# A change to a kernel

A Trainium2 kernel in raw Bass. Each change is traced through the code before it is run; then its result is given, and at the end why.

## The inputs

From the reference program:

~~~python
D_MODEL = 1024
BATCH = 1
SEQ = 256
DEPTH = 2
N_MIXERS = 2
N_A_LAYERS = (DEPTH + 1) // 2
N_B_LAYERS = DEPTH // 2
Q_BLOCK = 128
SB_HEADS = 16
SB_HEAD_DIM = D_MODEL // SB_HEADS
DSA_HEADS = 16
DSA_LATENT = 128
DSA_V_DIM = D_MODEL // DSA_HEADS
IDX_HEADS = 8
IDX_DIM = 64
TOPK_MAX = 256
DSA_IN = DSA_HEADS * DSA_LATENT + DSA_LATENT + IDX_HEADS * IDX_DIM + IDX_DIM + IDX_HEADS
NUM_BUCKETS = 32
MAX_DISTANCE = 128
FFN_DIM = 2816
CONV_W = 3
RMS_EPS = 1e-6
NEG = -1e30
DEPTH_2 = 1
MIX_WIDTH = D_MODEL
ATTN_HEAD_DIM = 64
ATTN_WIDTH = MIX_WIDTH // 2
ATTN_HEADS = ATTN_WIDTH // ATTN_HEAD_DIM
ATTN_KV_HEADS = ATTN_HEADS // 4
ATTN_KV_WIDTH = ATTN_KV_HEADS * ATTN_HEAD_DIM
WINDOW = 128
ATTN_BLOCK = 128
HGRN_KEY_DIM = 128
HGRN_WIDTH = MIX_WIDTH - ATTN_WIDTH
HGRN_HEADS = HGRN_WIDTH // HGRN_KEY_DIM
HGRN_VAL_DIM = HGRN_WIDTH // HGRN_HEADS
HGRN_KEY_WIDTH = HGRN_HEADS * HGRN_KEY_DIM
CHUNK = 64
IN_COLS = sum(IN_SPLITS)
CONV_WIDTH = 3
N_MOD = 6
EPS = 1e-6
def setup_inputs(seed=0):
    out = dict(first_inputs(seed))
    for name, value in second_inputs(seed + 1).items():
        if name != "x":
            out[name + "_2"] = value
    return out
def setup_inputs(seed=0):
    import zlib
    import numpy as np
    out = dict(_drawn_inputs(seed))
    spreads = {}
    factors = {'ada_b': 3.166,
     'norm_mix': 2.838,
     'dsa_q_norm': 8.0,
     'dsa_k_norm': 8.0,
     'ffn_conv_b': 8.0,
     'mix_norm_g_2': 4.412,
     'b_in_2': 4.715,
     'attn_sinks_2': 64.0,
     'attn_out_g_2': 27.07,
     'hgrn_lb_logits_2': 8.0,
     'hgrn_out_g_2': 8.0,
     'ffn_norm_g_2': 3.934,
     'conv_b_2': 22.126}
    for name, (base, spread) in spreads.items():
        noise = np.random.default_rng([zlib.crc32(name.encode()), seed]).standard_normal(out[name].shape)
        drawn = base * np.exp(spread * noise) if base else spread * noise
        out[name] = __import__('jax').numpy.asarray(drawn.astype(out[name].dtype))
    for name, factor in factors.items():
        out[name] = (out[name] * factor).astype(out[name].dtype)
    return out
~~~

## The kernel

This version passes the check below. Parts that the changes do not touch are left out, as marked.

~~~python
from contextlib import ExitStack
import numpy as np
import concourse.bass as bass
from concourse import mybir
F32 = mybir.dt.float32
BF16 = mybir.dt.bfloat16
I32 = mybir.dt.int32
ACT = mybir.ActivationFunctionType
ALU = mybir.AluOpType
AXX = mybir.AxisListType.X
T = 256
D = 1024
P = 128
KC = D // P
# ... lines 15 to 34 left out
HH = 4
LEVELS = (128, 64, 32, 16, 8, 4, 0)
# ... lines 37 to 48 left out
class Count:
    def __init__(self, by=1):
        self.by, self.n = by, 0
    def next(self, k=1):
        self.n += k
        return self.value()
    def value(self, ago=0):
        return self.by * (self.n - ago)
# ... lines 57 to 63 left out
def build(nc, A, out):
    es = ExitStack()
    with es:
# ... lines 67 to 74 left out
        ada_slot = [sb(f"ada_slot{k}", [P, D]) for k in range(KC)]
# ... lines 76 to 82 left out
        ada_acc = sb("ada_acc", [P, NMOD * D])
# ... lines 84 to 117 left out
        fm = sb("fm", [P, 6, T])
        kn = sb("kn", [P, T])
        gqk = sb("gqk", [P, 1])
        vals = ada_acc[:, H * T:H * T + 2 * D].rearrange("p (t n) -> p t n", t=2)
# ... lines 122 to 135 left out
        hq, hf, hg, hgi, hk, hb = (ada_acc[:, n * D:(n + 1) * D] for n in range(6))
# ... lines 137 to 141 left out
        decay = (hf, bias0_flat[:, 0:D], bias0_flat[:, D:2 * D])
        decayed = ada_slot
        fm_flat = fm.rearrange("p c t -> p (c t)")
        score, cross = fm_flat[:, 0:D], fm_flat[:, D:D + HH * P]
# ... lines 146 to 156 left out
        PS = es.enter_context(nc.psum_tensor("PS", [P, 8, 512], F32))
        unit_full = [sem(f"unit_full{u}") for u in range(4)]
        unit_read = [sem(f"unit_read{u}") for u in range(4)]
# ... lines 160 to 293 left out
        def _(sp):
            bk = Book(sems)
            def slot_free(s):
                c = bk(f"slot_used{s}")
                if c.n:
                    sp.wait_ge(slot_used[s], c.value())
# ... lines 300 to 302 left out
            def load_ada(l, n, ks=range(KC)):
                for k in ks:
                    c = bk(f"ada_used{k}")
                    if c.n:
                        sp.wait_ge(ada_used[k], c.value())
                    c.next()
                    sp.dma_start(ada_slot[k][:, :], ada_w[l][k * P:(k + 1) * P, bass.ds(n * D, D)])\
# ... lines 310 to 338 left out
            def load_qkv(i, which=range(3)):
                for s in which:
                    at = sb_slot(i, s)
                    slot_free(at)
                    load(at, slot[at][:, :, :], kslab(sb_w_in)[:, :, bass.ds(i * SLAB + s * D, SLAB)])
# ... lines 344 to 409 left out
            sp.dma_start(final_g[:, :], bass.AP(tensor=g.tensor, offset=g.offset, ap=[[0, P], [1, D]])).then_inc(final_loaded, 16)
# ... lines 411 to 471 left out
        def _(pe):
            bk = Book(sems)
            mm = pe.matmul
            def fill(u):
                c = bk(f"unit_full{u}")
                if c.n:
                    pe.wait_ge(unit_read[u], c.value())
# ... lines 479 to 481 left out
            def was_read(u, ago=0):
                pe.wait_ge(unit_read[u], bk(f"unit_full{u}").value(ago))
            def mods(v, u):
                c = bk("mods_full")
                if c.n:
                    pe.wait_ge(mods_read, c.value())
                c.next()
                pe.wait_ge(ada_used[KC - 1], bk(f"ada_used{KC - 1}").next(2))
                for i in range(2):
                    acc = ada_acc[:, (v + i) * D:(v + i + 1) * D].rearrange("p (c j) -> p c j", c=KC)
                    for n in range(4):
                        last = mm(PS[32 * n:32 * n + 32, 2 * u + i, T:2 * T], ones[:, 0:32], acc[:, :, 32 * n:32 * n + 32],
                                  start=True, stop=True, skip_group_check=True)
                last.then_inc(mods_full, 1)
            def shift_mods():
                bk("mods_full").next()
                pe.wait_ge(ada_used[KC - 1], bk(f"ada_used{KC - 1}").next())
                acc = ada_acc[:, 0:D].rearrange("p (c j) -> p c j", c=KC)
                for n in range(4):
                    last = mm(PS[32 * n:32 * n + 32, 7, T:2 * T], ones[:, 0:32], acc[:, :, 32 * n:32 * n + 32],
                              start=True, stop=True, skip_group_check=True)
                last.then_inc(mods_full, 1)
            def shift_products():
                pe.wait_ge(shift_ready, 1)
                for s in range(2):
                    for k in range(KC):
                        q = k % 4
                        last = mm(PS[32 * q:32 * q + 32, 4 + s, 0:SLAB], mod[:, k:k + 1].to_broadcast([P, 32]), slot[s][:, k, :],
# ... lines 510 to 513 left out
                for s in range(2):
                    pe.wait_ge(rows_ready, s + 1)
                    for m in range(2):
                        last = mm(PS[:, 2 * s + m, 0:T], shift_rows[:, s, m * P:(m + 1) * P],
# ... lines 518 to 521 left out
            def mods_taken():
                pe.wait_ge(mods_read, bk("mods_full").value())
            def norm(parts, bank=4, free_slot=None):
                for c in range(KC):
# ... lines 526 to 528 left out
                    last = mm(PS[32 * q:32 * q + 32, bank, 0:T], ones[:, 0:32], hT[:, c, :], start=c < 4, stop=c >= 4,
# ... lines 530 to 533 left out
            def norm_total(bank=4):
                pe.wait_ge(part_ready, bk("part_ready").next())
                mm(PS[:, bank, 0:T], quarter[:, :], part_sum[:, :], start=True, stop=True).then_inc(stat_full, 1)
            def h_wait():
                pe.wait_ge(h_ready, bk("h_ready").next(KC))
            def project_unshifted(bank, s, m, by_chunk=False):
                for k in range(KC):
                    if by_chunk:
                        pe.wait_ge(scaled_ready, k + 1)
                    mm(PS[:, bank, 0:T], slot[s][:, k, m * P:(m + 1) * P], oT[:, k, :], start=k == 0, stop=False)
            def project(bank, s, m, x, first_frees=None, half=0, by_chunk=False):
                for k in range(KC):
                    if by_chunk:
                        pe.wait_ge(h_ready, bk("h_ready").next())
                    last = mm(PS[:, bank, half * T:half * T + T], slot[s][:, k, m * P:(m + 1) * P], x[:, k, :],
# ... lines 549 to 552 left out
            def project_raw(bank, s, m, first_frees=None, by_chunk=False, total=None, n=P):
                for k in range(KC):
# ... lines 555 to 558 left out
                    last = mm(PS[0:n, bank, 0:T + 1], slot[s][:, k, m * P:m * P + n], xg[:, k, 0:T + 1],
# ... lines 560 to 565 left out
            def out_products(l, n, chunks, frees=None):
                half = second(l, n)
                for m in range(2):
                    for k in chunks:
                        last = mm(PS[:, 2 * OUT_UNITS[l][n] + m, half * T:half * T + T], slot[OUT_SLOTS[l][n]][:, k, m * P:(m + 1) * P],
# ... lines 571 to 592 left out
            def ffn(l):
# ... lines 594 to 600 left out
                def down(j_odd, g, start=False, stop=False, first_frees=None):
# ... lines 602 to 606 left out
                    for c in range(KC):
                        last = mm(PS[:, c // 2, (c % 2) * T:(c % 2) * T + T],
                                  w[:, j_odd * D + c * P:j_odd * D + (c + 1) * P], act[:, j_odd, :],
# ... lines 610 to 673 left out
            for k in range(KC):
                pe.wait_ge(ada_loaded[k], 16)
                acc = ada_slot[k].rearrange("p (c j) -> p c j", c=KC)
                for n in range(4):
                    last = mm(PS[32 * n:32 * n + 32, 6, T:2 * T], cond[:, k:k + 1].to_broadcast([P, 32]),
# ... lines 679 to 695 left out
            def sb_value(i):
# ... lines 697 to 699 left out
                for tt in range(2):
                    for k in range(KC):
                        if i == 0 and tt == 0:
                            pe.wait_ge(h_ready, bk("h_ready").next())
                        last = mm(PS[:, 2 + tt, 0:SLAB], hT[:, k, tt * P:(tt + 1) * P], slot[s][:, k, :],
# ... lines 705 to 708 left out
            def sb_scores(i):
# ... lines 710 to 712 left out
                for m in range(2):
                    fill(2 + m)
                    for lo_t, hi_t, lo_k in ((0, T, 0), (T, T + P, P)):
                        for e in range(2):
                            b, lo = 4 + 2 * m + e, 64 * e
                            last = mm(PS[:, b, lo_t:hi_t], kT[lo:lo + 64, m, lo_k:lo_k + P], qT[lo:lo + 64, m, lo_k:T],
# ... lines 719 to 721 left out
                    for e in range(2):
                        b = 4 + 2 * m + e
                        diagonal = PS[:, b, :].rearrange("p (x t) -> p x t", x=4)[:, 0:3:2, :]
                        last = mm(diagonal, ident_b[:, :], strict_b[:, :].unsqueeze(1).to_broadcast([P, 2, P]),
                                  start=False, stop=True, skip_group_check=True)
                    last.then_inc(unit_full[2 + m], 1)
            def sb_suffix(frees):
                for m in range(2):
                    fill(2 + m)
                    for e in range(2):
                        b, h = 4 + 2 * m + e, 2 * m + e
                        first = mm(PS[:, b, 0:T + P], neg_tri[:, :], esp[:, h, 0:T + P], start=False, stop=False,
# ... lines 734 to 736 left out
                        last = mm(PS[:, b, P:T], neg_ones[:, :], esp[:, h, T:T + P], start=False, stop=True,
                                  skip_group_check=True)
                    last.then_inc(unit_full[2 + m], 1)
            def sb_mix(u=0):
                fill(u)
                for m in range(2):
                    if u == 0:
                        was_read(2 + m)
                    for lo_p, hi_p, lo_t, tt in ((0, T, 0, 0), (T, T + P, P, 1)):
                        for e in range(2):
                            h, lo = 2 * m + e, 64 * e
                            last = mm(PS[lo:lo + 64, 2 * u + m, lo_t:T], vtok[:, tt, h * 64:h * 64 + 64],
# ... lines 749 to 811 left out
            def values(tt):
                fill(0)
                for g in range(2):
                    last = mm(PS[:, g, :], fm[:, 0, tt * P:(tt + 1) * P], uv_w[:, 8 * g:8 * g + 8, :], start=True, stop=True)
                last.then_inc(unit_full[0], 1)
            def index(pair):
                u = 1 + 2 * (pair % 2)
                fill(u)
                for t_lo, t_hi, k_hi, at in ((0, P, P, 0), (P, T, T, P)):
                    for e in range(2):
                        lo = 64 * e
                        last = mm(PS[:, 2 * u + e, at:at + k_hi], fm[lo:lo + 64, 1 + pair, t_lo:t_hi],
# ... lines 824 to 840 left out
            mm(PS[:, 4, 0:T], ones[:, :], k_sq[:, :], start=True, stop=True).then_inc(unit_full[2], 1)
# ... lines 842 to 850 left out
            def scores(p):
# ... lines 852 to 859 left out
                for e in range(2):
                    mm(PS[:, 4 + e, 0:P], qh[:, b, e, 0:P], kn[:, 0:P], start=True, stop=True, skip_group_check=True)
                    last = mm(PS[:, 4 + e, P:384], qh[:, b, e, P:T], kn[:, :], start=False, stop=True, skip_group_check=True)
                last.then_inc(unit_full[2], 1)
            def query_sums(p):
# ... lines 865 to 868 left out
                for e in range(2):
                    for tt in range(2):
                        at = 32 * (2 * e + tt)
                        last = mm(PS[at:at + 32, 2 if p == 1 else 3, 0:P], ones[:, 0:32],
# ... lines 873 to 888 left out
            def mix(p):
# ... lines 890 to 894 left out
                for tt, t_lo, p_lo, p_hi in ((0, 0, 0, T), (1, P, T, 384)):
                    for e in range(2):
                        lo = 64 * e
                        last = mm(PS[lo:lo + 64, 2, t_lo:T], vals[:, tt, p * P + lo:p * P + lo + 64],
# ... lines 899 to 936 left out
            mixer_begin()
            pe.wait_ge(band_ready, 1)
            def pair(s, u, frees, by_chunk=False):
                arrived(s)
                fill(u)
                project(2 * u, s, 0, hT, first_frees=frees, by_chunk=by_chunk)
                project(2 * u + 1, s, 1, hT).then_inc(unit_full[u], 1)
            def tokens(s, u, frees):
                arrived(s)
                fill(u)
                for tt in range(2):
                    for k in range(KC):
                        last = mm(PS[:, 2 * u + tt, 0:SLAB], hT[:, k, tt * P:(tt + 1) * P], slot[s][:, k, :],
                                  start=k == 0, stop=k == KC - 1)
                        if tt == 0 and k == 0 and frees is not None:
                            last.then_inc(slot_used[frees], 1)
                last.then_inc(unit_full[u], 1)
            def window_keys(frees):
                arrived(0)
                fill(1)
                project(2, 0, 0, hT, first_frees=frees)
                for tt in range(2):
                    for k in range(KC):
                        last = mm(PS[:, 3, tt * P:(tt + 1) * P], hT[:, k, tt * P:(tt + 1) * P], slot[0][:, k, P:2 * P],
                                  start=k == 0, stop=k == KC - 1)
                last.then_inc(unit_full[1], 1)
            def window_scores(kv, frees):
                for m in range(2):
                    fill(2 + m)
                    for lo_t, hi_t, q_lo, hi_k in ((0, P, 0, P), (P, 384, P, T)):
                        for e in range(2):
                            b, lo = 4 + 2 * m + e, 64 * e
                            last = mm(PS[:, b, lo_t:hi_t], qT[lo:lo + 64, m, q_lo:q_lo + P], kT[lo:lo + 64, kv, 0:hi_k],
                                      start=q_lo == 0, stop=False, skip_group_check=True)
                            if frees is not None:
                                last.then_inc(slot_used[frees], 1)
                                frees = None
                    for e in range(2):
                        last = mm(PS[:, 4 + 2 * m + e, 0:384], ident_b[:, :], band_b[:, :], start=False, stop=True,
                                  skip_group_check=True)
                    last.then_inc(unit_full[2 + m], 1)
            def window_turn(frees):
                for m in range(2):
                    pe.wait_ge(p_ready, bk("p_ready").next())
                    fill(2 + m)
                    for e in range(2):
                        for n in range(3):
                            last = pe.transpose(PS[:, 4 + 2 * m + e, n * P:(n + 1) * P],
                                                esp[:, 2 * m + e, n * P:(n + 1) * P], ident[:, :])
                            if frees is not None:
                                last.then_inc(slot_used[frees], 1)
                                frees = None
                    last.then_inc(unit_full[2 + m], 1)
            def window_mix(kv, u, frees=None):
                was_read(2)
                was_read(3)
                fill(u)
                for m in range(2):
                    for lo_p, hi_p, lo_t, tt in ((0, T, 0, 0), (T, 384, P, 1)):
                        for e in range(2):
                            lo = 64 * e
                            last = mm(PS[lo:lo + 64, 2 * u + m, lo_t:T], vtok[:, tt, kv * 64:kv * 64 + 64],
                                      prob[:, 2 * m + e, lo_p:hi_p], start=tt == 0, stop=tt == 1, skip_group_check=True)
                            if frees is not None:
                                last.then_inc(slot_used[frees], 1)
                                frees = None
                last.then_inc(unit_full[u], 1)
            def level(n, u):
                size = LEVELS[n]
                pe.wait_ge(decayed_ready, n + 1)
                fill(u)
                for h in range(HH):
                    if size == P:
                        last = mm(PS[:, 2 * u, h * P:(h + 1) * P], decayed[n][:, h * T:h * T + P],
                                  decayed[n][:, h * T + P:h * T + T], start=True, stop=True)
                        continue
                    for tt in range(2):
                        lo = h * T + tt * P
                        k, q = (decayed[n], decayed[n] if size else decayed[n + 1])
                        if size == P // 2:
# ... lines 1017 to 1022 stand in the diff
            pair(4, 1, 3, by_chunk=True)
            pair(5, 0, 4)
            window_keys(5)
            pair(1, 0, 0)
            pair(2, 1, 1)
            mods_taken()
            was_read(0)
            window_scores(0, 2)
            pair(3, 0, None)
            tokens(4, 1, 3)
            window_turn(4)
            tokens(5, 0, None)
            window_mix(0, 1, 5)
            window_scores(1, None)
            pair(0, 0, None)
            pair(1, 1, 0)
            window_turn(1)
            level(0, 0)
            level(1, 1)
            window_mix(1, 2)
            level(2, 0)
            level(3, 3)
            pe.wait_ge(attn_squared, 1)
            fill(2)
            for c in range(4):
                last = mm(PS[:, 4, 0:T], ones[:, :], attn_sq[:, c, :], start=c == 0, stop=c == 3)
            last.then_inc(unit_full[2], 1)
            level(4, 1)
            level(5, 0)
            level(6, 1)
            pe.wait_ge(attn_scaled, 1)
            out_start(2, 0, 4)
            was_read(0)
            fill(1)
            for h in range(HH):
                o = PS[:, 2 + h // 2, (h % 2) * T:(h % 2) * T + T]
                v0, v1 = hgi[:, h * P:(h + 1) * P], hgi[:, HH * P + h * P:HH * P + (h + 1) * P]
                mm(o[:, 0:P], v0, score[:, h * P:(h + 1) * P], start=True, stop=True)
                mm(o[:, P:T], v1, score[:, (HH + h) * P:(HH + h + 1) * P], start=True, stop=False)
                last = mm(o[:, P:T], v0, cross[:, h * P:(h + 1) * P], start=False, stop=True)
            last.then_inc(unit_full[1], 1)
            out_start(2, 1, 4)
            was_read(1)
            fill(2)
            for h in range(HH):
                last = mm(PS[:, 4 + h // 2, (h % 2) * T:(h % 2) * T + T], ones[:, :], sq_flat[:, h * T:(h + 1) * T],
                          start=True, stop=True)
            last.then_inc(unit_full[2], 1)
            out_start(2, 2, 4)
            out_start(2, 3, 4)
            pe.wait_ge(mixed_ready, 1)
            out_projection(2, started=(4, 4, 4, 4))
            ffn(2)
            fill(2)
            fill(3)
            for c in range(KC):
                pe.wait_ge(x_turned, c + 1)
                for tt in range(2):
                    last = pe.transpose(PS[:, 4 + 2 * tt + c // 4, (c % 4) * P:(c % 4) * P + P],
                                        xT[:, c, tt * P:(tt + 1) * P], ident[:, :])
                    if c % 4 == 3:
                        last.then_inc(unit_full[2 + tt], 1)
        @block.scalar
        def _(act_e):
            bk = Book(sems)
            def full(u):
                act_e.wait_ge(unit_full[u], bk(f"unit_full{u}").next())
            def skip(u, k=1):
                bk(f"unit_full{u}").next(k)
            def link(ins):
                ins.then_inc(act_step, 1)
                act_e.wait_ge(act_step, bk("act_step").next())
            def root(dst, ps):
                full(2)
                link(act_e.activation(dst, ps, ACT.Ln, bias=eps_col[:, :]))
                act_e.activation(dst, dst, ACT.Exp, scale=-0.5).then_inc(unit_read[2], 1)
            def norm_root(bank):
                act_e.preload_act_table(ACT.Ln)
                act_e.wait_ge(stat_full, bk("stat_full").next())
                link(act_e.activation(rstd[:, :], PS[:, bank, 0:T], ACT.Ln, bias=eps_col[:, :]))
# ... lines 1103 to 1108 left out
            def squares(c, k):
                act_e.activation(hT[:, c:c + k, :], xT[:, c:c + k, :], ACT.Square, scale=D ** -0.5).then_inc(sq_ready, 1)
            def norm_raw(units):
                act_e.wait_ge(gain_ready, bk("gain_ready").next())
                for n in range(4):
                    if not (n and units[n - 1] == units[n]):
                        skip(units[n])
                        act_e.wait_ge(unit_read[units[n]], bk(f"unit_full{units[n]}").value())
# ... lines 1117 to 1121 left out
            def norm_mixer():
                for n in range(4):
                    if n % 2 == 0:
                        act_e.wait_ge(x_part_ready, bk("x_part_ready").next())
                    else:
                        act_e.wait_ge(unit_read[n // 2], bk(f"unit_full{n // 2}").value())
# ... lines 1128 to 1152 left out
            full(0)
            act_e.activation(cond[:, :], PS[:, 0, 0:2 * KC], ACT.Silu).then_inc(unit_read[0], 1)
            for u in (1, 2):
                full(u)
# ... lines 1157 to 1159 left out
            act_e.wait_ge(unit_read[2], bk("unit_full2").value())
# ... lines 1161 to 1169 left out
            def sb_query():
                full(0)
# ... lines 1172 to 1174 left out
            for i in range(4):
# ... lines 1176 to 1180 left out
                link(last)
# ... lines 1182 to 1186 left out
                for m in range(2):
                    full(2 + m)
# ... lines 1189 to 1201 left out
            full(1)
# ... lines 1203 to 1207 left out
            def read_v(tt):
                full(0)
                act_e.activation(vals[:, tt, :].rearrange("p (b n) -> p b n", b=2), PS[:, 0:2, :], ACT.Copy)\
                    .then_inc(unit_read[0], 1)
            def read_index(pair):
                m = pair % 2
                u = 1 + 2 * m
                full(u)
# ... lines 1216 to 1225 left out
            def read_q(p):
                b = p % 2
                u = 3 if p == 1 else 0
                full(u)
# ... lines 1230 to 1251 left out
            def read_p(p):
                b = p % 2
                full(3)
# ... lines 1255 to 1277 left out
            def gate(dst, name_at, u, func, i):
                full(u)
# ... lines 1280 to 1284 left out
            def decays(n):
                size = LEVELS[n]
                act_e.wait_ge(diff_ready, n + 1)
                if not size:
                    act_e.activation(decayed[n][:, :], decay[n % 3], ACT.Exp)
                    act_e.activation(decayed[n + 1][:, :], decay[n % 3], ACT.Exp, scale=-1.0).then_inc(decay_ready, 1)
                elif size == P:
# ... lines 1292 to 1294 left out
                else:
                    e = decay[n % 3].rearrange("p (n w) -> p n w", w=2 * size)
                    act_e.activation(e[:, :, 0:size], e[:, :, 0:size], ACT.Exp, scale=-1.0)
                    act_e.activation(e[:, :, size:2 * size], e[:, :, size:2 * size], ACT.Exp).then_inc(decay_ready, 1)
            def window_exp():
                for m in range(2):
                    full(2 + m)
# ... lines 1302 to 1308 left out
            def window_probs():
                for m in range(2):
                    full(2 + m)
# ... lines 1312 to 1318 left out
            act_e.wait_ge(unit_read[1], bk("unit_full1").value())
# ... lines 1320 to 1341 left out
            full(0)
            act_e.activation(cross, PS[:, 0, :], ACT.Copy).then_inc(unit_read[0], 1)
            full(1)
            act_e.wait_ge(score_zeroed, 1)
            act_e.activation(score.rearrange("p (x t) -> p x t", t=P)[0:64, :, 64:P],
# ... lines 1347 to 1349 left out
            act_e.wait_ge(unit_read[2], bk("unit_full2").value())
# ... lines 1351 to 1357 left out
            full(1)
            act_e.activation(sq_flat[:, 0:D].rearrange("p (b n) -> p b n", b=2), PS[:, 2:4, :], ACT.Square,
                             scale=P ** -0.5)
            act_e.activation(oT_flat[:, D:2 * D].rearrange("p (b n) -> p b n", b=2), PS[:, 2:4, :], ACT.Copy)\
                .then_inc(unit_read[1], 1)
            root(sq_flat[:, D:2 * D].rearrange("p (b n) -> p b n", b=2), PS[:, 4:6, :])
# ... lines 1364 to 1366 left out
            for half in range(2):
                for tt in range(2):
                    full(2 + tt)
                    act_e.activation(sq_flat[:, (2 * half + tt) * 512:(2 * half + tt + 1) * 512], PS[:, 4 + 2 * tt + half, :],
                                     ACT.Square, scale=D ** -0.5,
# ... lines 1372 to 1377 left out
        def _(dve):
            bk = Book(sems)
            def full(u):
                dve.wait_ge(unit_full[u], bk(f"unit_full{u}").next())
            def skip(u, k=1):
                bk(f"unit_full{u}").next(k)
            def link(ins):
                ins.then_inc(dve_step, 1)
                dve.wait_ge(dve_step, bk("dve_step").next())
            def ada(l, n, ks):
                cbase = KC if l == 2 else 0
                dst = ada_acc[:, bass.ds(n * D, D)]
                for k in ks:
# ... lines 1391 to 1394 left out
                    else:
                        dve.wait_ge(ada_used[k - 1], bk(f"ada_used{k - 1}").value())
# ... lines 1397 to 1399 left out
            def mods(l, v, u, mod_tmp=mod_tmp):
# ... lines 1401 to 1404 left out
                dve.wait_ge(mods_read, bk("mods_full").value())
                link(dve.tensor_reduce(msum[:, :], mod_tmp.rearrange("p v c j -> p (v c) j"), AXX, ALU.add))
                ins = dve.tensor_tensor(mod[:, v * KC:(v + 2) * KC], msum[:, :], col(f"ada_b{l}", v * KC, 2 * KC), ALU.add)
                for which, vec, at, g in ((0, 1, 0, f"norm_mix{l}"), (1, 4, 4, f"norm_ffn{l}")):
                    if v == at:
                        link(ins)
# ... lines 1411 to 1416 left out
                link(ins)
            def vector_sum(bank, v, read=None):
                ps = PS[:, bank, T:2 * T].rearrange("p (c j) -> p c j", j=32)
                ins = dve.tensor_tensor(mod_tmp[:, 0, :, :], ps, lane[:, :].unsqueeze(1).to_broadcast([P, KC, 32]), ALU.mult)
                if read is None:
                    link(ins)
                else:
                    ins.then_inc(read, 1)
                    dve.wait_ge(read, bk("mods_full").value())
                link(dve.tensor_reduce(msum[:, 0:KC], mod_tmp[:, 0, :, :], AXX, ALU.add))
                return dve.tensor_tensor(mod[:, v * KC:(v + 1) * KC], msum[:, 0:KC], col("ada_b0", v * KC, KC), ALU.add)
            def root():
                skip(2)
                dve.wait_ge(unit_read[2], bk("unit_full2").value())
# ... lines 1431 to 1440 left out
            def shift_column(shift):
                link(dve.tensor_copy(xg[:, :, T:T + 1], mod[:, shift * KC:(shift + 1) * KC].unsqueeze(2)))
            def out_projection(gate, units=OUT_UNITS[0], after=None):
                shift_column(3)
                for n in range(4):
                    u = units[n]
                    half = 1 if n and units[n - 1] == u else 0
                    if not half:
                        full(u)
# ... lines 1450 to 1458 left out
            def ffn(l):
                both = l < 2
                def normalise(odd):
                    full(2 + odd)
# ... lines 1463 to 1467 left out
                    link(ins)
# ... lines 1469 to 1471 left out
                    link(ins)
                def chunk(j, odd, g_ps=None, v_ps=None):
                    if g_ps is None:
                        full(2 + odd)
# ... lines 1476 to 1479 left out
                    if both and c.n:
                        dve.wait_ge(act_ready[odd], c.value())
# ... lines 1482 to 1485 left out
                    for n, (dst, ps, off) in enumerate(parts):
                        dve.wait_ge(dve_step, st.value(len(parts) - 1))
# ... lines 1488 to 1490 left out
                    for n, (dst, ps, off) in enumerate(parts):
                        dve.wait_ge(dve_step, st.value(len(parts) - 1 - n))
# ... lines 1493 to 1495 left out
                def product(odd, normalised=False):
                    dve.wait_ge(silu_ready, bk("silu_ready").next())
                    c = bk(f"act_used{odd}")
                    if c.n:
                        dve.wait_ge(act_used[odd], c.value())
# ... lines 1501 to 1507 left out
                    else:
                        bk(f"act_ready{odd}").next()
                        dve.wait_ge(unit_read[2 + odd], bk(f"unit_full{2 + odd}").value())
# ... lines 1511 to 1538 left out
                for c in range(KC):
                    if c % 4 == 0:
                        dve.wait_ge(down_part, bk("down_part").next())
                    elif c % 4 == 2:
                        dve.wait_ge(unit_full[c // 4], bk(f"unit_full{c // 4}").value())
                    ins = dve.scalar_tensor_tensor(xT[:, c, :], PS[:, c // 2, (c % 2) * T:(c % 2) * T + T],
                                                   mod[:, 5 * KC + c:5 * KC + c + 1], xT[:, c, :], ALU.mult, ALU.add)
                    if not both:
                        ins.then_inc(x_turned, 1)
                        continue
# ... lines 1549 to 1557 left out
            full(0)
# ... lines 1559 to 1568 left out
            link(ins)
            link(dve.scalar_tensor_tensor(gain[:, 0:KC], mod[:, KC:2 * KC], 1.0, col("norm_mix0", 0, KC), ALU.add, ALU.mult))
# ... lines 1571 to 1577 left out
            def sb_key():
                full(1)
                dve.tensor_copy(kT[:, :, :], PS[:, 2:4, 0:T]).then_inc(unit_read[1], 1)
            def sb_value():
                full(1)
# ... lines 1583 to 1586 left out
            for i in range(4):
                for m in range(2):
                    full(2 + m)
# ... lines 1590 to 1604 left out
                full(u)
# ... lines 1606 to 1612 left out
                elif i == 2:
                    full(0)
# ... lines 1615 to 1624 left out
            full(0)
# ... lines 1626 to 1630 left out
            dve.wait_ge(unit_read[0], bk("unit_full0").value())
# ... lines 1632 to 1637 left out
            link(dve.scalar_tensor_tensor(gqk[:, :], col("dsa_q_norm"), float(DL) ** -0.5, col("dsa_k_norm"),
                                          ALU.mult, ALU.mult))
            skip(1)
            full(2)
            dve.tensor_copy(fm[:, 3:5, :], PS[:, 4:6, 0:T]).then_inc(unit_read[2], 1)
            full(3)
            dve.tensor_scalar(wi_tok[:, :, :], PS[:, 6, 0:2 * IH].rearrange("p (t h) -> p t h", t=2), float(IH) ** -0.5,
                              None, ALU.mult).then_inc(unit_read[3], 1)
            dve.wait_ge(unit_read[3], bk("unit_full3").value())
# ... lines 1647 to 1650 left out
            for pair in range(IH // 2):
# ... lines 1652 to 1654 left out
                dve.wait_ge(unit_read[u], bk(f"unit_full{u}").value())
                for e in range(2):
                    h = 2 * pair + e
                    for tt, (lo, hi) in enumerate(segs):
                        r, w, acc = relu[:, m, e, lo:hi], wi_tok[:, tt, h:h + 1], isc[:, lo:hi]
                        if h:
                            dve.wait_ge(dve_step, st.value(1))
# ... lines 1662 to 1664 left out
                dve.wait_ge(dve_step, st.value())
                if pair < 2:
                    dve.memset(top8[:, m, :], 0.0).then_inc(relu_used[m], 1)
            for n in range(TOPK // 8):
                for tt, (lo, hi) in enumerate(segs):
                    left = work if n else isc
                    link(dve.max(top8[:, tt, :], left[:, lo:hi]))
                    link(dve.match_replace(work[:, lo:hi], top8[:, tt, :], left[:, lo:hi], GONE))
# ... lines 1673 to 1676 left out
            link(dve.tensor_scalar(work[:, :], work[:, :], -2e38, NEG, ALU.is_gt, ALU.mult))
            def masked(p):
                two = slice(2 * p, 2 * p + 2)
                link(dve.tensor_tensor(bias0[:, two, :], bias1[:, two, P:T],
                                       work[:, 0:P].unsqueeze(1).to_broadcast([P, 2, P]), ALU.add))
                link(dve.tensor_tensor(bias1[:, two, :], bias1[:, two, :],
                                       work[:, P:384].unsqueeze(1).to_broadcast([P, 2, T]), ALU.add))
            def logits(p):
                b = p % 2
                full(2)
                dve.wait_ge(qrs_ready, bk("qrs_ready").next())
                link(dve.reciprocal(qrs[:, b, :, :], qrs[:, b, :, :]))
                for e in range(2):
                    n = 2 * b + e
                    dve.scalar_tensor_tensor(esp[:, n, 0:P], PS[:, 4 + e, 0:P], qrs[:, b, e, 0:1],
                                             bias0[:, 2 * p + e, :], ALU.mult, ALU.add)
                    ins = dve.scalar_tensor_tensor(esp[:, n, P:384], PS[:, 4 + e, P:384], qrs[:, b, e, 1:2],
                                                   bias1[:, 2 * p + e, :], ALU.mult, ALU.add)
                ins.then_inc(unit_read[2], 1)
                dve.wait_ge(unit_read[2], bk("unit_full2").value())
                for tt, (lo, hi) in enumerate(segs):
                    ins = dve.tensor_reduce(nmax[:, b, tt, :], esp[:, 2 * b:2 * b + 2, lo:hi], AXX, ALU.max)
                link(ins)
                dve.tensor_scalar(nmax[:, b, :, :], nmax[:, b, :, :], -1.0, None, ALU.mult).then_inc(logits_ready, 1)
            def probabilities(p):
                b = p % 2
                dve.wait_ge(exp_ready, bk("exp_ready").next())
                link(dve.reciprocal(psum_p[:, b, :, :], psum_p[:, b, :, :]))
                for e in range(2):
                    for tt, (lo, hi) in enumerate(segs):
                        x = esp[:, 2 * b + e, lo:hi]
                        ins = dve.tensor_scalar(x, x, psum_p[:, b, tt, e:e + 1], None, ALU.mult)
                ins.then_inc(p_ready, 1)
            def read_o(p):
                skip(3)
                full(1)
                dve.tensor_scalar(oT_flat[:, p * T:(p + 1) * T], PS[:, 2, 0:T], 1.0, None, ALU.mult)\
                    .then_inc(unit_read[1], 1)
            skip(0, 7)
            skip(3)
            dve.wait_ge(bias_loaded, 16 * (P // SKEW))
            masked(0)
            logits(0)
            masked(1)
            probabilities(0)
            for p in range(H // 2):
                if p < 7:
                    logits(p + 1)
                if p < 6:
                    masked(p + 2)
                read_o(p)
                if p < 7:
                    probabilities(p + 1)
            out_projection(2, units=OUT_UNITS[1])
            dve.tensor_tensor(lb[:, :], col("lb0", 0, HH), col("lb1", 0, HH), ALU.subtract).then_inc(lb_diff, 1)
            ffn(1)
            norm_parts(4)
            norm(0)
            full(0)
            for m in range(2):
                dve.tensor_tensor(hf[:, m * T:(m + 1) * T], PS[:, m, 0:T], rstd[:, :], ALU.mult)
            dve.tensor_tensor(f_bias[:, :], PS[:, 0:2, T:T + 1].rearrange("p m o -> p (m o)"), col("b_in", FH0 // P, 2), ALU.add)\
                .then_inc(unit_read[0], 1)
            dve.wait_ge(unit_read[0], bk("unit_full0").value())
            dve.nop().then_inc(f_raw_ready, 1)
            mods(2, 4, 3, mod_tmp_2)
            dve.wait_ge(lb_ready, 1)
            link(dve.tensor_scalar(omlb[:, :], lb[:, :], -1.0, 1.0, ALU.mult, ALU.add))
            hi_t = hgi.rearrange("p (t n) -> p t n", t=2)
            b_at = place["b_in"]
            segs = ((0, P), (P, 384))
            def diff(n):
                size = LEVELS[n]
                if n >= 3:
                    dve.wait_ge(decayed_ready, n - 2)
                if not size:
                    b, e = (x.rearrange("p (n w) -> p n w", w=NEAR) for x in (hb, decay[n % 3]))
                    mid = near_mid[:, 0:D // NEAR].unsqueeze(2)
                    link(dve.tensor_tensor(mid, b[:, :, 0:1], b[:, :, NEAR - 1:NEAR], ALU.add))
                    ins = dve.scalar_tensor_tensor(e, mid.to_broadcast([P, D // NEAR, NEAR]), 0.5, b, ALU.mult, ALU.subtract)
                elif size == P:
                    b, e = (x.rearrange("p (h t) -> p h t", h=HH) for x in (hb, decay[0]))
                    ins = dve.tensor_tensor(e[:, :, 0:P], b[:, :, 0:P], b[:, :, P - 1:P].to_broadcast([P, HH, P]),
                                            ALU.subtract)
                else:
                    b, e = (x.rearrange("p (n w) -> p n w", w=2 * size) for x in (hb, decay[n % 3]))
                    ins = dve.tensor_tensor(e, b, b[:, :, size - 1:size].to_broadcast([P, D // (2 * size), 2 * size]),
                                            ALU.subtract)
                ins.then_inc(diff_ready, 1)
            def decayed_near(n):
                dve.wait_ge(decay_ready, n + 1)
                dve.tensor_tensor(decayed[n][:, :], decayed[n][:, :], hk, ALU.mult)
                dve.tensor_tensor(decayed[n + 1][:, :], decayed[n + 1][:, :], hq, ALU.mult).then_inc(decayed_ready, 1)
            def decayed_halves(n):
# ... lines 1771 to 1779 stand in the diff
                for m in range(2):
                    c = b_at + 2 * i + m
                    ins = dve.tensor_scalar(qT[:, m, :], PS[:, m, 0:T], pcol[:, c:c + 1], 0.125, ALU.add, ALU.mult)
                ins.then_inc(unit_read[0], 1)
            def window_max(i):
                for m in range(2):
                    full(2 + m)
                    sink = sinks[:, i * 4 + 2 * m:i * 4 + 2 * m + 2].unsqueeze(1).to_broadcast([P, 2, 2])
                    for tt, (lo, hi_) in enumerate(segs):
                        ins = dve.tensor_reduce(nmax[:, m, tt, :], PS[:, 4 + 2 * m:6 + 2 * m, lo:hi_], AXX, ALU.max)
                    link(ins)
                    link(dve.tensor_tensor(nmax[:, m, :, :], nmax[:, m, :, :], sink, ALU.max))
                    link(dve.tensor_tensor(sink_e[:, m, :, :], sink, nmax[:, m, :, :], ALU.subtract))
                    dve.tensor_scalar(nmax[:, m, :, :], nmax[:, m, :, :], -1.0, None, ALU.mult).then_inc(logits_ready, 1)
            def window_norm():
                for m in range(2):
                    dve.wait_ge(unit_read[2 + m], bk(f"unit_full{2 + m}").value())
                    link(dve.tensor_tensor(psum_p[:, m, :, :], psum_p[:, m, :, :], sink_e[:, m, :, :], ALU.add))
                    link(dve.reciprocal(psum_p[:, m, :, :], psum_p[:, m, :, :]))
                    for e in range(2):
                        for tt, (lo, hi_) in enumerate(segs):
                            x = esp[:, 2 * m + e, lo:hi_]
                            ins = dve.tensor_scalar(x, x, psum_p[:, m, tt, e:e + 1], None, ALU.mult)
                    ins.then_inc(p_ready, 1)
                    skip(2 + m)
            def values(i, u):
                full(u)
                dve.tensor_tensor(hi_t[:, :, i * SLAB:(i + 1) * SLAB], PS[:, 2 * u:2 * u + 2, 0:SLAB],
                                  vi_bias[:, P + i * SLAB:P + (i + 1) * SLAB].unsqueeze(1).to_broadcast([P, 2, SLAB]),
                                  ALU.add).then_inc(unit_read[u], 1)
            def window_out(i, u):
# ... lines 1811 to 1816 stand in the diff
                dve.copy_predicated(score.rearrange("p (x t) -> p x t", t=P),
                                    mask.unsqueeze(1).to_broadcast([P, 2 * HH, P]),
                                    PS[:, 2 * u:2 * u + 2, :].rearrange("p b (h t) -> p (b h) t", t=P))\
                    .then_inc(unit_read[u], 1)
                dve.wait_ge(unit_read[u], bk(f"unit_full{u}").value())
            skip(1)
            dve.memset(score, 0.0).then_inc(score_zeroed, 1)
            dve.wait_ge(sig_ready, 1)
            for h in range(HH):
                x = hf[:, h * T:(h + 1) * T]
                ins = dve.tensor_scalar(x, x, omlb[:, h:h + 1], lb[:, h:h + 1], ALU.mult, ALU.add)
            link(ins)
            link(dve.tensor_scalar(hk, hf, -1.0, 1.0, ALU.mult, ALU.add))
            dve.tensor_scalar(hf, hf, 2.0 ** -64, None, ALU.max).then_inc(f_ready, 1)
            dve.wait_ge(g_ready, 1)
            for x in range(2 * HH):
                ins = dve.tensor_tensor_scan(hb[:, x * P:(x + 1) * P], ones[:, :], hf[:, x * P:(x + 1) * P], 0.0,
                                             ALU.mult, ALU.add)
            link(ins)
            diff(0)
            diff(1)
            diff(2)
            skip(0)
            full(1)
            k_ps, b = PS[:, 2, 0:T], kb[:, :]
            dve.tensor_scalar(kT[0:64, 0, :], k_ps[0:64], b[0:64, 0:1], None, ALU.add)
            dve.tensor_scalar(kT[64:P, 0, :], k_ps[0:64], b[0:64, 0:1], None, ALU.add)
            dve.tensor_scalar(kT[0:64, 1, :], k_ps[64:P], b[64:P, 1:2], None, ALU.add)
            dve.tensor_scalar(kT[64:P, 1, :], k_ps[64:P], b[64:P, 1:2], None, ALU.add)
            dve.tensor_tensor(vtok[:, :, 0:P], PS[:, 3, 0:T].rearrange("p (t n) -> p t n", t=2),
                              vi_bias[:, 0:P].unsqueeze(1).to_broadcast([P, 2, P]), ALU.add).then_inc(unit_read[1], 1)
            window_query(0)
            skip(1)
            dve.wait_ge(unit_read[0], bk("unit_full0").value())
            dve.wait_ge(unit_read[1], bk("unit_full1").value())
            window_max(0)
            for n in range(2):
                decayed_halves(n)
                diff(n + 3)
            window_norm()
            window_query(1)
            for n in range(2, 4):
                decayed_halves(n)
                diff(n + 3)
            values(0, 1)
            decayed_halves(4)
            values(1, 0)
            window_out(0, 1)
            window_max(1)
            skip(0)
            skip(1)
            decayed_halves(5)
            decayed_near(6)
            window_norm()
            skip(0)
# ... lines 1872 to 1878 stand in the diff
            take_scores(4, 1)
            dve.wait_ge(unit_read[2], rstd_taken)
            for c in range(4):
                ins = dve.scalar_tensor_tensor(oT[:, c, :], oT[:, c, :], col("attn_out_g", c), rstd[:, :],
                                               ALU.mult, ALU.mult)
            ins.then_inc(attn_scaled, 1)
            take_scores(5, 0)
            take_scores(6, 1)
            skip(1)
            root()
            for h in range(HH):
                ins = dve.scalar_tensor_tensor(oT[:, 4 + h, :], oT[:, 4 + h, :], col("hgrn_out_g", h),
                                               sq_flat[:, D + h * T:D + (h + 1) * T], ALU.mult, ALU.mult)
            link(ins)
            dve.tensor_tensor(oT_flat[:, D:2 * D], oT_flat[:, D:2 * D], hg, ALU.mult).then_inc(mixed_ready, 1)
            out_projection(2, units=OUT_UNITS[2])
            ffn(2)
            for tt in range(2):
                dve.wait_ge(ss_ready, tt + 1)
                dve.tensor_scalar(ss[:, tt, 0:1], ss[:, tt, 0:1], EPS, None, ALU.add).then_inc(ss_eps_ready, 1)
            dve.wait_ge(final_loaded, 16)
            for tt in range(2):
                dve.wait_ge(rtok_ready, tt + 1)
                link(dve.reciprocal(rtok[:, tt:tt + 1], rtok[:, tt:tt + 1]))
                for half in range(2):
                    lo = half * 512
                    dve.scalar_tensor_tensor(oT[:, 4 * tt + 2 * half:4 * tt + 2 * half + 2, :].rearrange("p c t -> p (c t)"),
                                             PS[:, 4 + 2 * tt + half, :], rtok[:, tt:tt + 1], final_g[:, lo:lo + 512],
                                             ALU.mult, ALU.mult).then_inc(o_ready, 1)
INPUTS = ["x", "c", "ada_w", "ada_b", "norm_mix", "norm_ffn", "sb_w_in", "sb_w_out", "dsa_w_in", "dsa_q_norm",
          "dsa_k_norm", "dsa_w_uv", "dsa_w_out", "rel_bias", "ffn_w_up", "ffn_conv_w", "ffn_conv_b", "ffn_w_down",
          "c_2", "ada_w_2", "ada_b_2", "mix_norm_g_2", "w_in_2", "b_in_2", "attn_sinks_2", "attn_out_g_2",
          "hgrn_lb_logits_2", "hgrn_out_g_2", "w_out_2", "ffn_norm_g_2", "w_up_2", "conv_w_2", "conv_b_2",
          "w_down_2", "final_norm_g_2"]
def kernel(**inputs):
    import numpy as _np
    import concourse.bacc as _bacc
    from concourse import mybir as _mybir
    from concourse.bass_utils import run_bass_kernel_spmd as _run
    nc = _bacc.Bacc("TRN2", target_bir_lowering=False, num_devices=1)
    arrays, aps = {}, {}
    for name in INPUTS:
        a = _np.ascontiguousarray(inputs[name])
        arrays[f"in_{name}"] = a
        aps[name] = nc.dram_tensor(f"in_{name}", a.shape, _mybir.dt.from_np(a.dtype), kind="ExternalInput").ap()
    out = nc.dram_tensor("out_0", (1, T, D), _mybir.dt.float32, kind="ExternalOutput").ap()
    build(nc, aps, out)
    r = _run(nc, [arrays], core_ids=[0])
    return r.results[0]["out_0"]
~~~

## The check

Each version is built for the chip and then run in the instruction-level simulator with its race detector on. The run must end, and the outputs must be finite and agree with the reference within bounds. A version can fail by a data race, a semaphore race, a deadlock, NaN or inf, wrong values, a read of memory that it has not written, or a refusal by the build. The simulator fills memory that was never written with NaN and refuses most reads of bytes that still belong to an earlier tile. The race detector takes semaphore waits and drains, with what follows from them, as order. Queue order serves between TensorE's matmuls and transposes, except in the row-tile case below; on another engine it does not order a compute instruction's write after an earlier compute instruction's read, whatever the distance. It also counts as data races, when nothing orders them, two engines on one PSUM bank and 32-partition quadrant, reads included; two matmuls from different row tiles of one tiling mode into one bank and quadrant; and two Pool instructions in which different Q7 cores both read or both write the same 16 partitions, the cores being counted from each operand's start partition. A wait on an engine's compute instruction covers its earlier compute instructions. Most reads of SBUF or PSUM bytes last written under another tensor's name are refused, padding included.

## Change 1, to the kernel above

~~~diff
--- before.py
+++ after.py
@@ -1017,6 +1017,12 @@
                             last = mm(PS[0:size, 2 * u + tt, h * P + size:(h + 1) * P], k[:, lo:lo + size],
                                       q[:, lo + size:lo + P], start=True, stop=True)
                             continue
+                        if size == P // 4:
+                            found = PS[0:2 * size, 2 * u + tt, h * P:(h + 1) * P].rearrange("p (b w) -> p b w", w=2 * size)
+                            packed = decayed[n][:, :].rearrange("p (s x w) -> p s x w", s=2, w=2 * size)
+                            last = mm(found[:, :, size:2 * size], packed[:, 0, 2 * h + tt, :], packed[:, 1, 2 * h + tt, :],
+                                      start=True, stop=True)
+                            continue
                         last = mm(PS[:, 2 * u + tt, h * P:(h + 1) * P], k[:, lo:lo + P], q[:, lo:lo + P],
                                   start=True, stop=True)
                 last.then_inc(unit_full[u], 1)
@@ -1771,9 +1777,13 @@
                 w = 2 * LEVELS[n]
                 out_v, k, q, e = (x.rearrange("p (n w) -> p n w", w=w)
                                   for x in (decayed[n][:, :], hk, hq, decay[n % 3]))
+                out_k, out_q = out_v[:, :, 0:w // 2], out_v[:, :, w // 2:w]
+                if LEVELS[n] == P // 4:
+                    out_k, out_q = (decayed[n][:, D // 2 * x:D // 2 * x + D // 2].rearrange("p (n w) -> p n w", w=w // 2)
+                                    for x in range(2))
                 dve.wait_ge(decay_ready, n + 1)
-                dve.tensor_tensor(out_v[:, :, 0:w // 2], k[:, :, 0:w // 2], e[:, :, 0:w // 2], ALU.mult)
-                dve.tensor_tensor(out_v[:, :, w // 2:w], q[:, :, w // 2:w], e[:, :, w // 2:w], ALU.mult)\
+                dve.tensor_tensor(out_k, k[:, :, 0:w // 2], e[:, :, 0:w // 2], ALU.mult)
+                dve.tensor_tensor(out_q, q[:, :, w // 2:w], e[:, :, w // 2:w], ALU.mult)\
                     .then_inc(decayed_ready, 1)
             def window_query(i):
                 full(0)
@@ -1811,6 +1821,14 @@
                 full(u)
                 dst = oT_flat[:, i * (2 * T):(i + 1) * (2 * T)].rearrange("p (c t) -> p c t", c=2)
                 dve.tensor_scalar(dst, PS[:, 2 * u:2 * u + 2, 0:T], 1.0, None, ALU.mult).then_inc(unit_read[u], 1)
+            def take_quarters(u):
+                full(u)
+                w = P // 4
+                found = PS[:, 2 * u:2 * u + 2, :].rearrange("p b (h t) -> p (b h) t", t=P)
+                kept = score.rearrange("p (x t) -> p x t", t=P)
+                link(dve.tensor_copy(kept[0:w, :, w:2 * w], found[0:w, :, w:2 * w]))
+                dve.tensor_copy(kept[2 * w:3 * w, :, 3 * w:P], found[w:2 * w, :, 3 * w:P]).then_inc(unit_read[u], 1)
+                dve.wait_ge(unit_read[u], bk(f"unit_full{u}").value())
             def take_scores(n, u):
                 full(u)
                 mask = same_b[:, n - 2, :].bitcast(mybir.dt.int16)
@@ -1872,7 +1890,7 @@
             skip(1)
             window_out(1, 2)
             dve.wait_ge(unit_read[1], bk("unit_full1").value())
-            take_scores(2, 0)
+            take_quarters(0)
             take_scores(3, 3)
             skip(2)
             rstd_taken = bk("unit_full2").value()
~~~

### Trace

1. The diff, hunk by hunk.
   - PE `level`: for `size == P // 4` (n = 2, called as `level(2, 0)`), the [128,128] product per (h, tt) becomes a [64,64] product into `PS[0:64, tt, ...]` at columns 32:64 and 96:128 of each 128-block, reading `decayed[2]` packed.
   - DVE `decayed_halves`: for n = 2, the keys go to columns 0:512 of `decayed[2]` and the queries to 512:1024.
   - DVE `take_quarters(u)` is new: two copies from banks 2u, 2u+1 into `score`, one `dve_step` link, one `unit_read[u]` increment and a wait.
   - The call `take_scores(2, 0)` becomes `take_quarters(0)`.

2. Does the packing hold every window once? With n = 2, w = 64 and `hk` viewed as [128,16,64]. `D // 2 * x` is 0 and then 512, so out_k is `decayed[2][:, 0:512]` as [128,16,32] and out_q is `[:, 512:1024]` in the same shape. The inputs `k[:, :, 0:32]`, `q[:, :, 32:64]` and the matching `e` slices are all [128,16,32]. The two writes are disjoint and together fill all 1024 columns. Window i lands at column 32i. Shapes agree.

3. Does PE read the same windows? `packed` is [128,2,8,64], and `packed[:, 0, 2h+tt, :]` is columns 64(2h+tt) to +64, that is, windows 2(2h+tt) and 2(2h+tt)+1. In `hk`, block (h, tt) starts at h*256 + tt*128 = 128(2h+tt), whose 64-wide windows have those same two indices. First trip h=0, tt=0: windows 0 and 1, columns 0:64. Middle h=2, tt=1: x = 5, columns 320:384, windows 10 and 11, source columns 640:768 = 2*256+128 onward. Last h=3, tt=1: x = 7, columns 448:512 for keys and 960:1024 for queries. The indices match.

4. What lands in PSUM? Stationary is 64 columns, so partitions 0:64: rows 0:32 are the keys at positions 0:32 of the block, rows 32:64 are the keys at positions 64:96. Moving is 64 columns: the first 32 are queries 32:64, the next 32 are queries 96:128. `found[:, :, size:2 * size]` is [64,2,32] with step 64, so they go to columns h*128+32..63 and h*128+96..127. Each product stays inside one 2 KiB bank. Both sides have 64 free elements. The passing code has a 2-D output with a 3-D moving operand (`acc[:, :, 32*n:32*n+32]`) and a 3-D output in `diagonal`; a 3-D output with a 2-D moving operand is the reverse pairing, equal in element count. No printed builder line decides it, so a small residue stays.

5. Could `start=True` on each of four products in a bank destroy earlier ones? The Trainium skill's PSUM page says a first matmul clears bits over bank × quadrants, not data. No product here accumulates, and the four h outputs use disjoint columns. Data for h = 0 survives the start of h = 3. All are fp32, with tile rows 0:128 and column start 0, so there is no row-tile conflict.

6. Does `take_quarters` place the numbers correctly? `found` is banks 0 and 1 viewed as x = 4*tt + h. `score` is consumed as `score[:, h*P...]` with v0 and `score[:, (HH+h)*P...]` with v1, so x = 4*tt + h there as well. The first copy moves rows 0:32, columns 32:64 to the same place: keys 0:32 against queries 32:64. The second reads rows 32:64, columns 96:128 and writes rows 64:96, columns 96:128: keys 64:96 against queries 96:128. Those are exactly the two size-32 off-diagonal quarters. The unwanted cross products (rows 0:32 at columns 96:128, rows 32:64 at columns 32:64) are never copied.

7. Is anything lost that the masked copy wrote? The construction of `same_b` is left out. Whether its first mask covered only the quarters or the whole upper part of each 64-window, keys later than queries must end as zero, and 32-wide diagonal blocks belong to levels 3 to 6, whose calls `take_scores(3, 3)` through `take_scores(6, 1)` remain. Other positions hold zero from `dve.memset(score, 0.0)`. Level 1 covers rows 0:64, columns 64:128 through ACT, disjoint from both new targets. Values stay equal.

8. Is the partition move legal? The inputs are PSUM fp32 starting at partition 0 or 32, and the outputs are SBUF starting at 0 or 64, each 32 partitions. Each copy has one input, so the rule on two SBUF inputs in different quadrants does not arise. The code already copies `k_ps[64:P]` to `kT[0:64, 1, :]`, a cross-quadrant move on the same engine. Each operand is three-dimensional with dim 0 as partition.

9. Is every PSUM byte read also written? Reads are rows 0:32 at columns 32:64 of every x and rows 32:64 at columns 96:128. Step 4 writes rows 0:64 at both column ranges for all eight blocks. No unwritten or stale cell is read.

10. Are writer and reader ordered through `decayed[2]`? The second tensor_tensor increments `decayed_ready`, the third increment by n order 0, 1, 2, and PE waits `decayed_ready, n + 1` = 3. A wait on a DVE instruction covers its earlier one, so the keys are in too. `decay_ready` 3 precedes the reads of `e`, and `diff` still waits before reusing the buffer. Order unchanged.

11. PSUM reads and reuse: `full(0)` waits for the increment on the last product of `level(2, 0)`, and PE's later `fill(0)` for `level(5, 0)` waits on `unit_read[0]`. That increment sits on the second copy, after `link` has completed the first. There is one unit_read increment, as before, so `unit_full0` bookkeeping keeps step.

12. The extra `dve_step`: `link` both increments and advances `bk("dve_step")`. The later waits of `ffn(2)` use `st`, whose definition is left out; other links of varying number already precede it and go through the same Book. The DVE waits for its own step at once, so no second increment can be in flight to meet it. No ambiguity arises.

13. Hazards on `score`: the memset is followed by many linked DVE instructions, so its completion is known. ACT's level-1 write is ordered by `dve.wait_ge(unit_read[1], ...)` just above the call. The next writer, `take_scores(3, 3)`, comes after the closing wait on `unit_read[0]`, which covers both copies. PE's product with `score` follows `fill(1)`, which waits for `take_scores(6, 1)`, later still on DVE. Each overlapping pair has a semaphore between.

14. Weighing. Packing, block index, row shift, coverage and counts all close. The riskiest new access is the second copy, reading `found[w:2 * w, :, 3 * w:P]` into rows 64:96; it is closed by the `packed` matmul placing the second window's keys on rows 32:64 and by the wait ending `take_quarters`. What remains is the builder's view of a 3-D output with a 2-D moving operand. The forecast is a pass.

Verdict before the run: it passes the check (chance of passing: 90 in 100).

### Result

The version passed the check. It also gave the right result on a Trainium2 chip.

## Why change 1 passed

A near version failed with a data race:

~~~text
RaceCondition: Single-core race (core 0)
WRITE(fm) without proper synchronization with prior op WRITE(fm) which is DVE instruction #908, but this WRITE is only synchronized with DVE instructions through #906.
Prior Instruction I-6990 : DVE TensorCopy wait:S[unit_full0]>=32 out=[dt.float32@fm_set+32:[[1536, 32], [128, 8], [1, 32]]] in=[dt.float32@PS_set+32:[[4096, 32], [128, 8], [1, 32]]] 
Current Instruction I-6993 : DVE CopyPredicated wait:S[unit_full3]>=48 out=[dt.float32@fm_set:[[1536, 128], [1, 1024]]] in=[dt.int16@same_b_set+128:[[640, 128], [0, 8], [1, 128]], dt.float32@PS_set+3072:[[4096, 128], [1, 1024]]]  update:S[unit_read3]++1
~~~

From that version to this one:

~~~diff
--- before.py
+++ after.py
@@ -1827,6 +1827,7 @@
                 found = PS[:, 2 * u:2 * u + 2, :].rearrange("p b (h t) -> p (b h) t", t=P)
                 kept = score.rearrange("p (x t) -> p x t", t=P)
-                dve.tensor_copy(kept[0:w, :, w:2 * w], found[0:w, :, w:2 * w])
+                link(dve.tensor_copy(kept[0:w, :, w:2 * w], found[0:w, :, w:2 * w]))
                 dve.tensor_copy(kept[2 * w:3 * w, :, 3 * w:P], found[w:2 * w, :, 3 * w:P]).then_inc(unit_read[u], 1)
+                dve.wait_ge(unit_read[u], bk(f"unit_full{u}").value())
             def take_scores(n, u):
                 full(u)
~~~

The packed level keeps the right numbers: `packed[:, 0, 2 * h + tt, :]` takes columns 64(2h+tt) onward. The first window's keys then sit on PSUM rows 0:32 and the second's on rows 32:64, where the two copies of `take_quarters` read.

The easier break is order. `take_quarters(0)` writes two parts of `score`, and the next call, `take_scores(3, 3)`, runs `copy_predicated` over all of it on the same engine. The near version had neither the `link` nor the closing wait. Its message names that pair: TensorCopy writing `fm_set+32`, 32 partitions of 8 by 32, then CopyPredicated writing 128 partitions of 1024, synchronized only through #906 while the copy is #908. `score` is the first 1024 columns of `fm`.

The rule comes from the check: waits and drains are order, and queue order on the vector engine did not serve for this write after write, as the message shows. The line that closes it is `dve.wait_ge(unit_read[u], bk(f"unit_full{u}").value())`, since a wait on the second copy covers the first. By that rule it should suffice without the `link` (not run); the two copies write disjoint partitions. The second copy likely had the same hazard, though the message does not name it.

The trace in hindsight. The forecast was right. Step 13 decided it, with "comes after the closing wait on `unit_read[0]`, which covers both copies"; step 11 accounts for the increment on the second copy. Step 4 left open whether a 3-D output with a 2-D moving operand builds; the pass and the chip result settle that. Step 7 rested on the left-out content of `same_b`, and step 12 on the left-out definition of `st`; the correct result settles both for this version. The trace did not single out the write after write on `score` as the riskiest place, but it closed it with the right line.

To carry over. When one vector write is replaced by several whose region a later vector instruction overwrites, check that a semaphore wait that covers the last of them, or an explicit drain, comes before that overwrite; an increment meant for another engine gives the vector engine no order by itself.
